# A change to a kernel

A Trainium2 kernel in raw Bass. Each change is traced through the code before it is run; then its result is given, and at the end why.

## The inputs

From the reference program:

~~~python
D_MODEL = 1024
BATCH = 1
SEQ = 512
DEPTH = 2
CHUNK = 64
Q_BLOCK = 128
EPS = 1e-6
SSD_HEAD_DIM = 64
SSD_WIDTH = D_MODEL // 2
SSD_HEADS = SSD_WIDTH // SSD_HEAD_DIM
SSD_GROUPS = 2
SSD_STATE = 64
CONV_WIDTH = 4
XBC_WIDTH = SSD_WIDTH + 2 * SSD_GROUPS * SSD_STATE
POOL_WINDOWS = (2, 4, 8, 16)
POOL_GROUPS = len(POOL_WINDOWS)
POOL_WIDTH = D_MODEL // 4
POOL_GROUP_DIM = POOL_WIDTH // POOL_GROUPS
SB_HEAD_DIM = 64
SB_WIDTH = D_MODEL // 4
SB_HEADS = SB_WIDTH // SB_HEAD_DIM
MIX_WIDTH = SSD_WIDTH + POOL_WIDTH + SB_WIDTH
IN_WIDTH = SSD_WIDTH + XBC_WIDTH + SSD_HEADS + POOL_WIDTH + 3 * SB_WIDTH
PEER_HEADS = 8
PEER_TOPK = 16
N_KEYS = 128
N_EXPERTS = N_KEYS * N_KEYS
PEER_QDIM = 256
PEER_HALF = PEER_QDIM // 2
PEER_BLOCK = 128
kernel_name = "hybrid_ssd_pool_stickbreak_peer"
_drawn_inputs = setup_inputs
def setup_inputs(seed: int = 0):
    key = jax.random.key(seed)
    ks = jax.random.split(key, 22)
    L, D = DEPTH, D_MODEL
    f32 = jnp.float32
    nrm = jax.random.normal
    dt0 = jnp.exp(jax.random.uniform(ks[9], (L, SSD_HEADS), f32,
                                     float(np.log(1e-3)), float(np.log(1e-1))))
    return {
        'x': nrm(ks[0], (BATCH, SEQ, D), f32),
        'c': nrm(ks[1], (BATCH, D), f32),
        'ada_w': nrm(ks[2], (L, D, 6 * D), f32) * (0.5 * D ** -0.5),
        'ada_b': nrm(ks[3], (L, 6 * D), f32) * 0.01,
        'mix_norm_g': 1.0 + 0.05 * nrm(ks[4], (L, D), f32),
        'ffn_norm_g': 1.0 + 0.05 * nrm(ks[5], (L, D), f32),
        'w_in': nrm(ks[6], (L, D, IN_WIDTH), f32) * D ** -0.5,
        'conv_w': nrm(ks[7], (L, CONV_WIDTH, XBC_WIDTH), f32) * CONV_WIDTH ** -0.5,
        'conv_b': nrm(ks[8], (L, XBC_WIDTH), f32) * 0.01,
        'dt_bias': dt0 + jnp.log(-jnp.expm1(-dt0)),
        'a_log': jnp.log(jax.random.uniform(ks[10], (L, SSD_HEADS), f32, 1.0, 16.0)),
        'd_skip': 1.0 + 0.05 * nrm(ks[11], (L, SSD_HEADS), f32),
        'ssd_norm_g': 1.0 + 0.05 * nrm(ks[12], (L, SSD_WIDTH), f32),
        'pool_w': nrm(ks[13], (L, POOL_GROUPS, POOL_GROUP_DIM, POOL_GROUP_DIM), f32) * POOL_GROUP_DIM ** -0.5,
        'pool_scale': 1.0 + 0.1 * nrm(ks[14], (L, POOL_WIDTH), f32),
        'w_out': nrm(ks[15], (L, MIX_WIDTH, D), f32) * MIX_WIDTH ** -0.5,
        'peer_wq': nrm(ks[16], (L, D, PEER_HEADS * PEER_QDIM), f32) * D ** -0.5,
        'peer_keys': nrm(ks[17], (L, PEER_HEADS, 2, N_KEYS, PEER_HALF), f32) * PEER_HALF ** -0.5,
        'peer_u': nrm(ks[18], (L, N_EXPERTS, D), f32) * D ** -0.5,
        'peer_v': nrm(ks[19], (L, N_EXPERTS, D), f32),
        'final_norm_g': 1.0 + 0.05 * nrm(ks[20], (D,), f32),
    }
def setup_inputs(seed=0):
    import zlib
    import numpy as np
    out = dict(_drawn_inputs(seed))
    spreads = {}
    factors = {'conv_b': 3.489}
    for name, (base, spread) in spreads.items():
        noise = np.random.default_rng([zlib.crc32(name.encode()), seed]).standard_normal(out[name].shape)
        drawn = base * np.exp(spread * noise) if base else spread * noise
        out[name] = jnp.asarray(drawn.astype(out[name].dtype))
    for name, factor in factors.items():
        out[name] = (out[name] * factor).astype(out[name].dtype)
    return out
~~~

## The kernel

This version passes the check below. Parts that the changes do not touch are left out, as marked.

~~~python
from contextlib import ExitStack
import concourse.bass as bass
from concourse import mybir
F32 = mybir.dt.float32
F32R = mybir.dt.float32r
F16 = mybir.dt.float16
BF16 = mybir.dt.bfloat16
U32 = mybir.dt.uint32
ALU = mybir.AluOpType
ACT = mybir.ActivationFunctionType
AX = mybir.AxisListType
P = 128
# ... lines 13 to 15 left out
T = 512
NT = T // P
EPS = 1e-6
HEADS = 8
HD = 64
SB_HEADS = 4
XS0, B0, C0, XP0, Z0, Q0, K0, V0 = 0, 4, 5, 6, 8, 12, 13, 14
PAIR = 4
# ... lines 24 to 27 left out
N_Q = 16
N_KEYS = 128
OUT0 = N_IN
WQ0 = OUT0 + N_OUT
U0 = WQ0 + N_Q
EV0 = U0 + N_KEYS
# ... lines 34 to 40 left out
ADA_GROUPS = ADA_COLS // T
# ... lines 42 to 44 left out
FIRST_ADA = (0, 2, 1, 4, 3, 6, 5, 7)
assert sorted(FIRST_ADA) == list(range(KT))
SEGS = 16
PH = 8
TOPK = 16
HK = PH * TOPK
# ... lines 51 to 55 left out
EXTRA = 32
SLOTS = P // EXTRA
TG = P + EXTRA
TD = T - TG
RAWS = 3
GROUP = 4
GROUPS = N_KEYS // GROUP
GKEPT = 2
GWIDE = 64
GSTORED = 4
GCHUNK = (TD - GKEPT * GWIDE) // GSTORED
GSPILL = GSTORED * GCHUNK
QUAD = 4
QUADS = TD // QUAD
CHUNK_FIRST = [c * GCHUNK // QUAD for c in range(GSTORED)] + [(GSPILL + c * GWIDE) // QUAD for c in range(GKEPT + 1)]
assert GCHUNK % QUAD == 0 and GSPILL + GKEPT * GWIDE == TD and CHUNK_FIRST[-1] == QUADS
def chunk_of(q):
    c = max(c for c in range(GSTORED + GKEPT) if CHUNK_FIRST[c] <= q)
    return c, q - CHUNK_FIRST[c]
# ... lines 75 to 100 stand in the diff
    return [(c, part) for c in range(GSTORED) for part in range(STORES)
            if CHUNK_FIRST[c + 1] - 1 in quads_of(n - part)]
assert sum(len(stores_of(n)) for n in range(N_KEYS)) == GSTORED * STORES
HELD = GROUP
# ... lines 105 to 108 left out
UG = HK + EXTRA
GATHERS = 2 * UG
EARLY_GATHERS = (0, 6, 7, 7)
EARLY = sum(EARLY_GATHERS)
AHEAD = 30
AHEAD_SLOTS = 12
AHEAD_FROM = 4
AHEAD_SET = 4
POOL_GATHER_AT = [11, 12, 13, 14, 15, 16, 17, 18, 19, 20, 21, 22, 23, 24, 25, 26, 27, 28, 29, 30, 31, 33, 34, 35, 37, 38]
U_GATHERS = [0] * N_KEYS
# ... lines 119 to 129 stand in the diff
PARAMS = [("ada_b", 48), ("g_mix", KT), ("g_ffn", KT), ("conv_w", 24), ("conv_b", 6), ("ssd_g", 4),
          ("pool_scale", 2), ("d_skip", 4), ("dt_bias", HEADS), ("a_log", HEADS),
          ("w_dt", KT * HEADS), ("pool_w", 2 * P)]
PCOL = {}
_c = 0
for _n, _w in PARAMS:
    PCOL[_n] = (_c, _w)
# ... lines 137 to 142 left out
assert [c for n in range(N_Q - 1) for c in chunks_of(n)] == list(range(GAP_ADA, ADA_CHUNKS))
# ... lines 144 to 151 left out
class Steps:
    def __init__(self, eng, sem, settled=None):
        self.eng, self.sem, self.settled, self.n = eng, sem, settled, 0
    def settle(self):
        self.eng.sem_inc(self.settled, 1)
    def mark(self, ins):
        ins.then_inc(self.sem, 1)
        self.n += 1
        return self.n
    def link(self, ins):
        ins.then_inc(self.sem, 1)
        self.n += 1
        self.eng.wait_ge(self.sem, self.n)
def build(nc, xT, cT, final_g, adaw, wst, params, keysT, u_0, u_1, v_0, v_1, g_dram, a_dram, outT):
    u_rows, v_rows = (u_0, u_1), (v_0, v_1)
    ctx = ExitStack()
    with ctx:
        def sb(name, shape, dt=F32, where=ctx):
            return where.enter_context(nc.sbuf_tensor(name, shape, dt))
        def sem(name):
            return ctx.enter_context(nc.semaphore(name))
# ... lines 173 to 177 left out
        iota = sb("iota", [P, P])
# ... lines 179 to 278 left out
        arg.append(raw_rows[:, 0:WA])
        zs += [raw_rows[:, WA:2 * WA], raw_rows[:, 2 * WA:3 * WA]]
        nlk.append(pj[:, Z0:Z0 + 4, :].rearrange("p a t -> p (a t)")[:, 0:WA])
# ... lines 282 to 287 left out
            return tile.rearrange("p (a b) -> p a b", b=2 * P)[:, 0:5:2, 0:P], tile[:, O4[3]:O4[3] + P]
        router = ExitStack()
        sb("r_pad", [P, N_IN * PJW], where=router)
        sb("r_h32", [P, KT * T], where=router)
# ... lines 292 to 298 stand in the diff
        topi = sb("topi", [P, NT, SEGS, TOPK], where=router)
        act_out = sb("act_out", [P, 2, 2, TD], where=router)
        ring = sb("ring", [P, RING, D], where=router)
        coef = sb("coef", [P, 2, TD], where=router)
        sb("r_coef", [P, D - 2 * TD], where=router)
        gidx = sb("gidx", [P, UG], U32, where=router)
        ggate = sb("ggate", [P, UG], where=router)
        gact = sb("gact", [P, UG], where=router)
        gcoef = sb("gcoef", [P, UG], where=router)
        router.close()
        r2 = ExitStack()
        i16 = sb("i16", [P, 2, NT, TOPK], U32, where=r2)
# ... lines 311 to 315 left out
        bestp = sb("bestp", [P, PH, TOPK], U32, where=r2)
        posu = sb("posu", [P, 2, HK], U32, where=r2)
        pick = sb("pick", [P, HK, TOPK], where=r2)
        route = sb("route", [P, 3, HK], where=r2)
# ... lines 320 to 343 stand in the diff
            return stages[:, c % 2, :, :].rearrange("p e t -> p (e t)")[:, 0:N_KEYS * GCHUNK].rearrange("p (e t) -> p e t", e=N_KEYS)
        ex = ExitStack()
        gates = [sb(f"gates{s}", [P, GSTORED, GROUP, GCHUNK], where=ex) for s in range(2)]
        sb("ex_to_gates", [P, 18432 - 2 * GSTORED * GROUP * GCHUNK], where=ex)
        act_in = [sb(f"act_in{s}", [P, 2, 2, TD], where=ex) for s in range(2)]
        c_hi_first = sb("c_hi_first", [P, 2, TD], F32R, where=ex)
        c_lo_first = sb("c_lo_first", [P, 1, TD], F32R, where=ex)
# ... lines 351 to 367 left out
        bank = [banks[:, i, :] for i in range(8)]
# ... lines 369 to 461 left out
        s_scv = sem("key_scores_taken")
        s_shift = sem("gate_exponent_ready")
        s_gexp = sem("gate_exp_ready")
# ... lines 465 to 471 stand in the diff
        s_gidx = sem("gather_rows_known")
        s_xtr = sem("extra_rows_spread")
        s_gidx2 = sem("extra_gather_rows_known")
# ... lines 475 to 509 left out
        def _(sp):
            sp.dma_start(cond[:, :], cT).then_inc(s_cin, 16)
            for h in range(2):
                half = slice(h * KT // 2, (h + 1) * KT // 2)
                sp.dma_start(x[:, half, :], xT[:, half, :]).then_inc(s_in[h], 16)
# ... lines 515 to 520 left out
            def store_act(l, p):
                sp.wait_ge(s_taken, l * TAKEN + p * 2 + (U0 + 4))
                sp.dma_start(a_dram[p // 2, :, p % 2, :, :], act_out[:, p % 2, :, :]).then_inc(s_ast[p % 2], 16)
            def load_acts(l, g):
                s = g % 2
                if g >= 3:
                    sp.wait_ge(s_cp, l * N_KEYS + (g - 1) * GROUP)
# ... lines 528 to 530 left out
            def load_gates(l, g):
                s = g % 2
                rows = row_of(g * GROUP)
                if g >= 2:
                    sp.wait_ge(s_cp, l * N_KEYS + (g - 1) * GROUP)
                sp.dma_start(gates[s][:, :, :, :],
                             g_dram[:, :, rows:rows + GROUP, :].rearrange("c p b t -> p c b t")
                             ).then_inc(s_gin[s], 16)
# ... lines 539 to 545 left out
            for l in range(LAYERS):
                for n in range(0 if l > 0 else RAWS, STREAM):
                    if l + 1 < LAYERS and n == U0 + 4:
                        sp.wait_ge(s_rhs, (l + 1) * RHS_PARTS)
                        sp.dma_start(par[:, :], params[l + 1]).then_inc(s_par, 16)
                    if n == OUT0 + 5:
                        sp.wait_ge(s_ymix, l * 2 + 2)
                        sp.dma_start(keys[:, :, :], keysT[l]).then_inc(s_keys, 16)
                    if n == U0 + GATE1 + 8:
                        for s in range(2):
                            sp.wait_ge(s_gst[s], (l + 1) * (GSTORED // 2) * STORES * 16)
                        sp.wait_ge(s_gv, (l + 1) * QUADS + 2)
                        load_acts(l, 1)
                    if n == U0 + GATE1 + 10:
                        load_gates(l, 0)
                    if n == U0 + GATE1 + 14:
                        load_gates(l, 1)
                    if n == EV0 + 2:
                        load_acts(l, 2)
                    if EV0 + 6 <= n < STREAM - 2 and (n - EV0 + 2) % GROUP == 0:
                        if n > EV0 + 6:
                            load_acts(l, (n - EV0 + 2) // GROUP)
                        load_gates(l, (n - EV0 + 2) // GROUP)
                    load_w(l, n)
                    if U0 + 6 <= n < EV0 + 6 - HELD and n % 2 == 0:
                        store_act(l, (n - U0 - 6) // 2)
# ... lines 572 to 576 left out
        def _(pool):
# ... lines 578 to 610 left out
            def lo(l, n):
# ... lines 612 to 614 left out
                pool.tensor_tensor(w_lo[g % 2][:, :, :].rearrange("p a b -> p (a b)"), w_raw[:, g % RAWS, :],
                                   w_hi[g % 2][:, :, :].rearrange("p a b -> p (a b)").bitcast(F32),
                                   ALU.subtract).then_inc(s_wl, 1)
# ... lines 618 to 647 left out
        def _(act):
            steps = Steps(act, s_act)
            def hi(l, n):
# ... lines 651 to 656 left out
                nc.scalar.activation(w_hi[g % 2][:, :, :].rearrange("p a b -> p (a b)"), w_raw[:, g % RAWS, :],
                                     ACT.Copy).then_inc(s_wh, 1)
            def norm_square(k):
                nc.scalar.activation(h32[:, k, :], x[:, k, :], ACT.Square).then_inc(s_sq, 1)
            def seed_root(psum, c, eps, sem_out):
                steps.link(nc.scalar.activation(nrm[:, 0, c], psum, ACT.Ln, bias=eps))
                nc.scalar.activation(nrm[:, 2, c], nrm[:, 0, c], ACT.Exp, scale=-0.5).then_inc(sem_out, 1)
# ... lines 664 to 673 left out
            def ada_rows(at, i):
# ... lines 675 to 678 left out
                nc.scalar.activation(row_place(n), bank[ADA_BANK[at][i]][:, :], ACT.Copy).then_inc(s_arow, 1)
            act.wait_ge(s_cin, 16)
            nc.scalar.activation(tiny[:, 0, 0:KT], cond[:, :], ACT.Silu).then_inc(s_cond, 1)
            for l in range(LAYERS):
# ... lines 683 to 706 left out
                def att_exps(h):
# ... lines 708 to 713 left out
                    nc.scalar.activation(ez[h % 2][:, :], ez[h % 2][:, :], ACT.Exp, scale=-1.0).then_inc(s_ez, 1)
# ... lines 715 to 717 left out
                def keep_high(h):
                    act.wait_ge(s_nlk, l * 4 + h + 1)
                    nc.scalar.activation(nlk_hi[h][:, :], nlk[h % 2][:, :], ACT.Copy).then_inc(s_nh, 1)
                def tile_copy(n):
                    scale = HD ** -0.5 if n in (Q0, Q0 + PAIR) else 1.0
                    nc.scalar.activation(pj[:, n, PAD:PJW], bank[n % 2][:, :], ACT.Copy, scale=scale).then_inc(s_taken, 1)
                for n in range(N_IN - 1):
# ... lines 725 to 735 left out
                    if n == 2:
                        act.wait_ge(s_dtg, l + 1)
                        nc.scalar.activation(dt_part, bank[4][:, :], ACT.Copy).then_inc(s_dtp, 1)
# ... lines 739 to 765 left out
                nc.scalar.activation(hH[:, 4:6, :], mixed[:, 4:6, :], ACT.Copy).then_inc(s_hh, 1)
                act.wait_ge(s_vt, l + 1)
                for j in range(2):
                    ins = nc.scalar.activation(v_tok[:, :, j * P:(j + 1) * P],
                                               bank[5 + j][:, :].rearrange("p (t c) -> p t c", t=NT), ACT.Copy)
                ins.then_inc(s_vtv, 1)
# ... lines 772 to 774 left out
                for g in range(2):
                    act.wait_ge(s_ymix, l * 2 + g + 1)
                    nc.scalar.activation(hH[:, 2 * g:2 * g + 2, :], mixed[:, 2 * g:2 * g + 2, :], ACT.Copy).then_inc(s_hh, 1)
# ... lines 778 to 789 left out
                nc.scalar.activation(hH[:, 6, :], mixed[:, 6, :], ACT.Copy).then_inc(s_hh, 1)
# ... lines 791 to 796 left out
                nc.scalar.activation(hH[:, 7, :], mixed[:, 7, :], ACT.Copy).then_inc(s_hh, 1)
# ... lines 798 to 800 left out
                for k in range(KT - 1):
                    act.wait_ge(s_taken, l * TAKEN + OUT0 + k + 3)
                    norm_square(k)
                    if k == 3:
                        hi(l, WQ0)
# ... lines 806 to 808 left out
                hi(l, WQ0 + 1)
                normed_hi(l, 1)
                for n in range(N_Q):
                    s = n % 2
                    hi(l, WQ0 + n + 2)
                    act.wait_ge(s_sc, l * N_Q + n + 1)
                    nc.scalar.activation(qT[:, s, :], bank[s][:, :], ACT.Copy).then_inc(s_taken, 1)
                    if n == N_Q - 1:
                        nc.scalar.preload_act_table_set("gelu_and_others")
                    if l == 0 and n in (5, 9):
                        ada_rows(1, (n - 5) // 4)
# ... lines 820 to 825 stand in the diff
                        act.wait_ge(s_ast[p % 2], (l * (GROUPS - 1) + p // 2) * 16)
                    nc.scalar.activation(act_out[:, p % 2, n % 2, :], bank[n % 2][:, 0:TD], ACT.Gelu).then_inc(s_taken, 1)
                    if n == ROW_STOP[3] + 1:
                        act.wait_ge(s_htr2, l + 1)
                        for h in range(2):
                            nc.scalar.activation(htok2[:, h * T:(h + 1) * T], bank[3 + h][:, :], ACT.Copy).then_inc(s_htv, 1)
                    if n in EXP_AT:
                        act.wait_ge(s_shift, l * NT + EXP_AT.index(n) + 1)
                        nc.scalar.activation(bestv[:, :, :], bestv[:, :, :], ACT.Exp).then_inc(s_gexp, 1)
                    for tt in range(2, NT + 1):
                        if n != ROW_STOP[tt] + 1:
# ... lines 837 to 845 stand in the diff
                            act.wait_ge(s_gst[c % 2], (l * (GSTORED // 2) + c // 2) * STORES * 16)
# ... lines 847 to 854 stand in the diff
                        act.wait_ge(s_gv, l * QUADS + CHUNK_FIRST[c + 1] + 2)
                        act.dma_start(g_dram[c][:, e, :].rearrange("p e t -> p (e t)"),
                                      gate_home(c)[:, e, :].rearrange("p e t -> p (e t)")).then_inc(s_gst[c % 2], 16)
                    if n >= N_KEYS - 2:
                        b = n - (N_KEYS - 2)
                        act.wait_ge(s_cp, l * N_KEYS + b + 1)
                        nc.scalar.activation(c_hi[b], coef[:, b, :], ACT.Copy).then_inc(s_chi, 1)
                act.wait_ge(s_gd, l * GATHERS + UG)
                nc.scalar.activation(gcoef[:, :], gact[:, :], ACT.Gelu).then_inc(s_ga, 1)
                for b in range(N_KEYS):
                    if b + 2 < N_KEYS:
                        act.wait_ge(s_cp, l * N_KEYS + b + 3)
                        nc.scalar.activation(c_hi[(b + 2) % GROUP], coef[:, b % 2, :], ACT.Copy).then_inc(s_chi, 1)
                    if b < N_KEYS - 1:
                        hi(l, EV0 + b + 2)
# ... lines 870 to 875 left out
        def _(pe):
            mm = nc.tensor.matmul
# ... lines 878 to 928 left out
            for l in range(LAYERS):
                def ada_chunk(at, c):
# ... lines 931 to 934 left out
                    first, final = 0, KT - 1
                    if n < KT:
                        first, final = FIRST_ADA[0], FIRST_ADA[-1]
# ... lines 938 to 943 left out
                def modulation(at, i, b):
# ... lines 945 to 947 left out
                    for m in range(T // P):
                        ins = mm(out[:, m, :], row_place(n)[:, m * P:(m + 1) * P], ident[:, 0:P:P // ADA_GROUPS], start=True, stop=True)
                    ins.then_inc(s_adam, 1)
# ... lines 951 to 991 left out
                def decay_sums():
                    pe.wait_ge(s_dta, l + 1)
                    mm(bank[5][:, 64:96], tri_le[:, :], tiny[:, 7, :], start=True, stop=True)
                    mm(bank[5][:, 96:128], ones[:, :], tiny[:, 7, :], start=True, stop=True).then_inc(s_acs, 1)
# ... lines 996 to 1128 left out
                def att_sums(h, rows=range(NT)):
# ... lines 1130 to 1134 left out
                    for i in rows:
                        b, o = ATT_BANK[h % 2][i]
                        for j in range(i, NT):
                            sign = neg_ge[:, :] if j == i else neg_ge[:, 0:1].broadcast_to([P, P])
                            out, part = bank[b][:, o + (j - i) * P:o + W4[i]], slice(O4[j], O4[j] + W4[j])
# ... lines 1140 to 1293 left out
                for tt in range(2, NT + 1):
# ... lines 1295 to 1299 left out
                        extra_rhs()
                    route_rows(tt - 1)
                    with pe.Fori(ROW_STOP[tt] // 2 + 1, ROW_STOP[tt + 1] // 2 if tt < NT else GATE0 // 2) as i:
                        for j in range(2):
# ... lines 1304 to 1315 stand in the diff
                    for j in range(tiles):
# ... lines 1317 to 1331 stand in the diff
                    for j in range(2):
                        u_tile(i * 2 + j, j)
                def v_block(b, j, first=False, final=False):
                    pe.wait_ge(s_wh, l * STREAM + b + (EV0 + 1))
                    pe.wait_ge(s_wl, l * STREAM + b + (EV0 + 1))
                    pe.wait_ge(s_coef, l * N_KEYS + b + 1)
                    for k in (2, 3, 4, 5, 6, 7, 0, 1) if first else range(KT):
                        if first and k < 2:
                            pe.wait_ge(s_taken, l * TAKEN + TAKEN + 1 + k)
                        for w, c in ((w_hi, c_hi), (w_hi, c_lo), (w_lo, c_hi)):
                            last = mm(bank[k][:, TG:T], w[j % 2][:, k, :], c[j],
                                      start=(first and w is w_hi and c is c_hi), stop=(final and w is w_lo))
# ... lines 1344 to 1351 left out
                pe.wait_ge(s_gv, l * QUADS + QUADS + 2)
# ... lines 1353 to 1364 left out
        def _(dve):
# ... lines 1366 to 1368 left out
            def lo(l, n):
# ... lines 1370 to 1375 left out
                v.tensor_tensor(w_lo[g % 2][:, :, :].rearrange("p a b -> p (a b)"), w_raw[:, g % RAWS, :],
                                w_hi[g % 2][:, :, :].rearrange("p a b -> p (a b)").bitcast(F32),
                                ALU.subtract).then_inc(s_wl, 1)
# ... lines 1379 to 1382 left out
            def normed(m):
                dve.wait_ge(s_root, m + 1)
                inv_root(bank[3][:, 0:P], D, slice(0, P)).then_inc(s_nroot, 1)
            def modulated(l, which):
# ... lines 1387 to 1394 left out
                for k in range(KT):
                    dve.wait_ge(s_hh, l * HI_PARTS + (which * (KT + 5) + k + 1))
                    v.scalar_tensor_tensor(hL[:, k, :], h32[:, k, :], mod[:, 3 * which, k:k + 1],
                                           hH[:, k, :].bitcast(F32), ALU.add, ALU.subtract).then_inc(s_rhs, 1)
# ... lines 1399 to 1401 left out
            for j, p0, w in ((0, 0, 2), (0, 64, 4), (1, 0, 8), (1, 64, 16)):
                ins = v.tensor_scalar(inv_count[p0:p0 + 64, j, :], inv_count[p0:p0 + 64, j, :], float(w), None, ALU.min)
            ins.then_inc(s_const, 1)
# ... lines 1405 to 1411 left out
            part = [tiny[:, 1 + i, 0:TOPK] for i in range(3)]
# ... lines 1413 to 1430 left out
            for l in range(LAYERS):
# ... lines 1432 to 1442 left out
                for k in range(KT):
                    ins = v.tensor_scalar(h32[:, k, :], h32[:, k, :], mod[:, 0, k:k + 1], None, ALU.add)
                ins.then_inc(s_h32, 1)
# ... lines 1446 to 1484 left out
                def decay_diffs():
# ... lines 1486 to 1488 left out
                    v.tensor_tensor(q(10), bank[5][:, 96:128], q(8), ALU.subtract).then_inc(s_acv, 1)
# ... lines 1490 to 1496 left out
                def cb_masked():
                    for g in range(2):
                        dve.wait_ge(s_cb, l * 2 + g + 1)
                        v.tensor_tensor(cbm[:, g, :, :], bank[5 - 2 * g][:, :].rearrange("p (t c) -> p t c", t=NT),
                                        tri_le[:, :].unsqueeze(1).broadcast_to([P, NT, P]), ALU.mult).then_inc(s_cbv, 1)
# ... lines 1502 to 1518 left out
                def scan_matrix(tt):
# ... lines 1520 to 1523 left out
                    for g in range(2):
                        dve.wait_ge(s_exp, l * 8 + tt * 2 + g + 1)
                        v.tensor_tensor(smat[:, g, :].rearrange("p (h c) -> p h c", h=4),
                                        seg[:, g, :].rearrange("p (h c) -> p h c", h=4),
                                        cbm[:, g, tt, :].unsqueeze(1).broadcast_to([P, 4, P]), ALU.mult).then_inc(s_sm, 1)
                def scan_taken(tt):
                    dve.wait_ge(s_y, l * NT + tt + 1)
                    if tt < NT - 1:
                        for g in range(2):
# ... lines 1533 to 1535 left out
                            if tt == 0:
                                ins = v.tensor_copy(st, gain)
                            else:
                                total = tiny[r, 13, tt * HEADS + 4 * g:tt * HEADS + 4 * g + 4].unsqueeze(2).broadcast_to([64, 4, HD])
                                link(v.tensor_tensor(st, st, total, ALU.mult))
                                ins = v.tensor_tensor(st, st, gain, ALU.add)
                            if g == 1:
                                ins.then_inc(s_st, 1)
                    if tt == 0:
                        v.tensor_copy(y_tok[:, tt, :], bank[3][:, :]).then_inc(s_yv, 1)
                    else:
                        for g in range(2):
                            c = slice(g * 256, (g + 1) * 256)
                            ins = v.tensor_tensor(heads(y_tok[:, tt, c]), heads(bank[4 + g][:, c]),
# ... lines 1550 to 1552 left out
                def zs_from(h, places, rows):
                    for i in rows:
                        b, o = places[i]
                        ins = v.tensor_copy(zs[h][:, O4[i]:O4[i] + W4[i]], bank[b][:, o:o + W4[i]])
# ... lines 1557 to 1561 left out
                for n in range(N_IN):
# ... lines 1563 to 1582 left out
                    if n == 13:
                        dve.wait_ge(s_pm, l + 1)
                        for j in range(2):
                            ins = v.tensor_scalar(mixed[:, 4 + j, :], bank[2 + 4 * j][:, :], pcol("pool_scale")[:, j:j + 1], None, ALU.mult)
                        ins.then_inc(s_pmv, 1)
# ... lines 1588 to 1611 left out
                    if n == 11:
                        link(v.tensor_tensor(pool_a[:, 1, 15:], pool_c[:, 1, 15:], pool_c[:, 1, 7:PJW - 8], ALU.add))
                        for p0, j, src in ((0, 1, pool_c), (64, 1, pool_a)):
                            ins = averaged(p0, j, src)
                        link(ins)
                        v.tensor_tensor(pooled[:, :, :], pooled[:, :, :], xp[:, :, PAD:], ALU.subtract).then_inc(s_pool, 1)
# ... lines 1618 to 1637 left out
                def keep_low(h):
                    dve.wait_ge(s_nh, l * 2 + h - 1)
                    v.tensor_tensor(nlk_lo[h][:, :], nlk[h % 2][:, :], nlk_hi[h][:, :].bitcast(F32), ALU.subtract).then_inc(s_nl, 1)
# ... lines 1641 to 1655 left out
                def y_root():
                    dve.wait_ge(s_yroot, l + 1)
                    inv_root(bank[1][:, 0:2 * P], 2 * P, slice(P, 3 * P)).then_inc(s_ynroot, 1)
                def y_normed(g):
                    dve.wait_ge(s_yrows, l * 2 + g + 1)
                    for j in (2 * g, 2 * g + 1):
                        ins = v.scalar_tensor_tensor(mixed[:, j, :], xbc[:, j, :], ssd_g[:, j:j + 1],
                                                     bank[g][:, :], ALU.mult, ALU.mult)
                    ins.then_inc(s_ymix, 1)
                def mixed_low(part, a, b):
                    dve.wait_ge(s_hh, l * HI_PARTS + (KT + part))
# ... lines 1667 to 1746 left out
                v.tensor_copy(htok2[:, :].rearrange("p (k s j) -> p k s j", k=KT, s=SLOTS),
                              h32[:, :, P:TG].unsqueeze(2).broadcast_to([P, KT, SLOTS, EXTRA])).then_inc(s_hsh, 1)
# ... lines 1749 to 1756 left out
                for n in range(N_Q + 1):
                    first = second = 0
                    if n < N_Q - 1:
                        lo(l, WQ0 + n + 3)
                    if n < N_Q:
                        dve.wait_ge(s_sc, l * N_Q + n + 3)
                        steps.settle()
                        first = mark(each(lambda tt: v.max(topv[:, tt, n, 0:8], scored(n, tt))))
                    if n >= 2:
                        dve.wait_ge(s_dve, listed)
                        first = mark(index_rows(n - 2))
# ... lines 1768 to 1771 left out
                    if n < N_Q:
                        dve.wait_ge(s_dve, first)
# ... lines 1774 to 1790 left out
                def gather_v(k):
                    n = l * GATHERS + UG + k
                    dve.wait_ge(*gather_sem(l, UG + k))
                    row = gather_slot(l, UG + k)
                    acc = vacc if k < HK else vacc2
                    if k in (0, HK):
                        ins = v.tensor_scalar(acc[:, :], row, gcoef[:, k:k + 1], None, ALU.mult)
                    else:
                        dve.wait_ge(s_gd, n)
                        ins = v.scalar_tensor_tensor(acc[:, :], row, gcoef[:, k:k + 1], acc[:, :],
                                                     ALU.mult, ALU.add)
                    ins.then_inc(s_gd, 1)
                def one_hots(q):
# ... lines 1804 to 1825 stand in the diff
                top_at = bank[5][:, HK:HK + PH]
                step_at = bank[5][:, 2 * HK:3 * HK].rearrange("p (h k) -> p h k", h=PH)
                row_at = bank[5][:, 3 * HK:4 * HK].rearrange("p (h k) -> p h k", h=PH)
                full = [P, PH, TOPK, TOPK]
# ... lines 1830 to 1832 left out
                def first_rows(tt):
# ... lines 1834 to 1836 left out
                    link(v.tensor_tensor(step_at[:, :, 1:TOPK], ti[:, :, 0, 1:TOPK], row_at[:, :, 0:TOPK - 1], ALU.subtract))
                    v.tensor_copy(row_at, ti[:, :, 1, :])
                def candidates(tt):
# ... lines 1840 to 1842 left out
                    for a, b, w in PAIR_BOXES:
                        box = [P, PH, b - a, w]
                        ins = v.tensor_tensor(cand[:, :, o:o + (b - a) * w].rearrange("p h (a b) -> p h a b", b=w),
# ... lines 1846 to 1855 left out
                def shifted():
                    link(v.tensor_copy(top_at, bestv[:, :, 0]))
                    v.tensor_tensor(bestv[:, :, :], bestv[:, :, :], top_at.unsqueeze(2).broadcast_to([P, PH, TOPK]),
                                    ALU.subtract).then_inc(s_shift, 1)
# ... lines 1860 to 1873 left out
                def picked(tt, a):
                    at, of, op, rows = ((first_at, pair_start[:, :], ALU.is_ge, step_at),
# ... lines 1876 to 1878 left out
                    for ranks, w in boxes:
                        box = [P, PH, 8, w]
                        ins = v.tensor_tensor(pk4[:, :, ranks, 0:w], by_rank(at)[:, :, ranks].unsqueeze(3).broadcast_to(box),
                                              of[:, 0:w].unsqueeze(1).unsqueeze(1).broadcast_to(box), op)
                    link(ins)
                    for ranks, w in boxes:
                        ins = v.tensor_tensor(pk4[:, :, ranks, 0:w], pk4[:, :, ranks, 0:w],
# ... lines 1886 to 1889 left out
                    for ranks, w in boxes:
                        ins = v.reduce_sum(by_rank(route[:, a, :])[:, :, ranks], pk4[:, :, ranks, 0:w], AX.X)
                    link(ins)
                def gated(tt):
# ... lines 1894 to 1896 left out
                    gate = ggate[:, 0:HK] if tt == 0 else route[:, 2, :]
                    ins = v.tensor_tensor(gate.rearrange("p (h k) -> p h k", h=PH), bestv[:, :, :],
# ... lines 1899 to 1903 left out
                    else:
                        ins.then_inc(s_rt, 1)
# ... lines 1906 to 1941 left out
                def coefs(b):
# ... lines 1943 to 1947 left out
                    if g == 0:
                        dve.wait_ge(s_taken, l * TAKEN + U0 + 2 + e + 1)
# ... lines 1950 to 1954 left out
                    v.tensor_tensor(coef[:, b % 2, 0:GSPILL].rearrange("p (c t) -> p c t", c=GSTORED),
                                    act[:, 0:GSPILL].rearrange("p (c t) -> p c t", c=GSTORED),
                                    gates[s][:, :, j, :], ALU.mult)
                    v.tensor_tensor(coef[:, b % 2, GSPILL:TD].rearrange("p (c t) -> p c t", c=GKEPT),
                                    act[:, GSPILL:TD].rearrange("p (c t) -> p c t", c=GKEPT),
                                    stages[:, :, e, :], ALU.mult).then_inc(s_cp, 1)
                def coef_low(b):
                    dve.wait_ge(s_chi, l * N_KEYS + b + 1)
                    v.tensor_tensor(c_lo[b % GROUP], coef[:, b % 2, :], c_hi[b % GROUP].bitcast(F32),
                                    ALU.subtract).then_inc(s_coef, 1)
                k = EARLY
                assert gathered == EARLY
# ... lines 1967 to 1984 stand in the diff
                        coefs(n - (N_KEYS - 2))
                    lo(l, U0 + n + 2)
                    if n >= N_KEYS - 2:
                        coef_low(n - (N_KEYS - 2))
                assert k == UG
# ... lines 1990 to 2082 left out
~~~

## The check

Each version is built for the chip and then run in the instruction-level simulator with its race detector on. The run must end, and the outputs must be finite and agree with the reference within bounds. A version can fail by a data race, a semaphore race, a deadlock, NaN or inf, wrong values, a read of memory that it has not written, or a refusal by the build. The simulator fills memory that was never written with NaN and refuses most reads of bytes that still belong to an earlier tile.

## Change 1, to the kernel above

~~~diff
--- before.py
+++ after.py
@@ -75,26 +75,29 @@
 ROW_STOP = {2: 20, 3: 28, 4: 38}
 EXP_AT = (6, 13, 21, 30)
 GATE0 = 42
-GATE1 = 102
-GATE_LOOP = 8
-OH_SLOTS = 4
+GATE1 = N_KEYS - 2
+GATE_LOOP = 6
+GATE_LOOPS = 13
+OH_SLOTS = 3
 EXPONENT = 0x7F800000
 MANTISSA = 0x007FFFFF
 GATE_UP = 12
 GATE_ONE = (127 + GATE_UP) << 23
 PARTS_AT = 2 * P - EXTRA
-PARTS1 = GATE0 + 8
 POOL_LO0 = U0 + 2
 GATHER0 = 37
 POOL_LO1 = U0 + GATHER0 + 2
 def quads_of(n):
+    i = n - GATE0
+    alone = GATE_LOOPS * GATE_LOOP
     if not GATE0 <= n < GATE1:
         return []
-    i = n - GATE0
-    first = i // 2 * 3 + i % 2
-    return [q for q in ([first] if i % 2 == 0 else [first, first + 1]) if q < QUADS]
+    if i < alone:
+        return [i]
+    extra = QUADS - (GATE1 - GATE0)
+    first = alone + 2 * min(i - alone, extra) + max(i - alone - extra, 0)
+    return [first, first + 1] if i - alone < extra else [first]
 assert [q for n in range(N_KEYS) for q in quads_of(n)] == list(range(QUADS))
-assert quads_of(PARTS1 + 1)[-1] * QUAD < PARTS_AT
 STORES = 4
 STORE_KEYS = N_KEYS // STORES
 def stores_of(n):
@@ -119,11 +122,10 @@
 for _n in range(GATHER0, GATE0):
     U_GATHERS[_n] = 2
 assert EARLY + sum(U_GATHERS) == AHEAD and len(POOL_GATHER_AT) <= AHEAD and POOL_GATHER_AT[-1] < GATHER0 + 2
-for _n in range(GATE0, GATE1):
-    U_GATHERS[_n] = 2 if len(quads_of(_n + 1)) < 2 and (_n - GATE0) // 2 % 5 not in (1, 3) else 1
-for _n in range(GATE1, N_KEYS - 1):
-    U_GATHERS[_n] = 2
-U_GATHERS[GATE1 + 1] = 3
+for _n in range(GATE0, N_KEYS - 1):
+    U_GATHERS[_n] = 1 if _n % 2 or len(quads_of(_n + 1)) > 1 or _n == N_KEYS - 2 else 2
+for _n in range(GATE0 + 7, N_KEYS, 10):
+    U_GATHERS[_n] += UG - EARLY - sum(U_GATHERS) > 0 and U_GATHERS[_n] == 1 and len(quads_of(_n + 1)) == 1
 assert sum(U_GATHERS) + EARLY == UG and U_GATHERS[N_KEYS - 1] == 0, (UG - EARLY, sum(U_GATHERS))
 V_GATHERS = [0] + [2 if _b % 4 == 3 or _b in (33, 65, 97) else 1 for _b in range(1, N_KEYS - 1)] + [0]
 assert sum(V_GATHERS) == UG, sum(V_GATHERS)
@@ -292,7 +294,8 @@
         sb("r_nrm", [P, 4 * T], where=router)
         keys = sb("keys", [P, SEGS, N_KEYS], where=router)
         qT = sb("qT", [P, 2, T], where=router)
-        idxT = sb("idxT", [P, 3, TD], where=router)
+        route_at = sb("route_at", [P, QUADS, 2, QUAD, 2], F16, where=router)
+        gate_pow = sb("gate_pow", [P, TD], where=router)
         spread = sb("spread", [P, P], where=router)
         sb("r_idx", [P, 3 * TG - P], where=router)
         topv = sb("topv", [P, NT, SEGS, TOPK], where=router)
@@ -320,24 +323,21 @@
         gsum = sb("gsum", [P, 2, PH], where=r2)
         r2.close()
         r3 = ExitStack()
-        onea = [sb(f"onea{s}", [P, QUAD, 2, P], F16, where=r3) for s in range(2)]
-        oneb = [sb(f"oneb{s}", [P, QUAD, P], BF16, where=r3) for s in range(2)]
-        sb("r3_low", [P, 2048 - 1536], where=r3)
+        oneh = [sb(f"oneh{s}", [P, 4, QUAD, P], F16, where=r3) for s in range(2)]
         stages = sb("stages", [P, 2, N_KEYS, GWIDE], where=r3)
         iota16 = sb("iota16", [P, P], F16, where=r3)
-        gate16 = sb("gate16", [P, 2 * 112], F16, where=r3)
-        sb("r3_idx", [P, 19904 - 18432 - 64 - 112], where=r3)
-        gate_hi = sb("gate_hi", [P, TD], where=r3)
-        onea += [sb(f"onea{s}", [P, QUAD, 2, P], F16, where=r3) for s in range(2, OH_SLOTS)]
-        oneb += [sb(f"oneb{s}", [P, QUAD, P], BF16, where=r3) for s in range(2, OH_SLOTS)]
-        gate_lo = sb("gate_lo", [P, TD], where=r3)
+        sb("r3_idx", [P, 20256 - 18432 - 64], where=r3)
+        oneh.append(sb("oneh2", [P, 4, QUAD, P], F16, where=r3))
+        gate_parts = sb("gate_parts", [P, QUADS, 2, QUAD, 2], F16, where=r3)
         r3.close()
-        gate_pow = idxT[:, 2, :]
+        mantissa = stages[:, 0, 0:4, :].rearrange("p e t -> p (e t)")[:, 0:PARTS_AT]
         def gather_slot(l, k):
             if k < AHEAD:
                 i = AHEAD_FROM + k % AHEAD_SLOTS
                 return stages[:, i // 8, :, :].rearrange("p e t -> p (e t)")[:, i % 8 * D:(i % 8 + 1) * D]
             return ring[:, (l * (GATHERS - AHEAD) + k - AHEAD) % RING, :]
+        def by_expert(l, q):
+            return bank[2 + q % 2][:, :].rearrange("p (t e) -> p e t" if l == 0 else "p (e t) -> p e t", t=QUAD)
         def gate_home(c):
             if c >= GSTORED:
                 return stages[:, c % 2, :, :]
@@ -465,7 +465,9 @@
         s_rt = sem("route_ready")
         s_rtt = sem("route_transposed")
         s_idx = sem("route_rows_ready")
-        s_oh = sem("one_hots_ready")
+        s_eq = sem("one_hots_ready")
+        s_bp = sem("gate_powers_in")
+        s_oh = sem("gate_parts_in")
         s_hsh = sem("gather_rhs_shifted")
         s_htr = sem("gather_rhs_transposed")
         s_htv = sem("gather_rhs_ready")
@@ -820,6 +822,13 @@
                 if l == 0:
                     ada_rows(1, 2)
                 for n in range(N_KEYS):
+                    for q in quads_of(n):
+                        act.wait_ge(s_eq, l * QUADS + q + 1)
+                        for t in range(QUAD):
+                            at = q * QUAD + t
+                            oh = oneh[q % OH_SLOTS][:, 1, t, :]
+                            ins = nc.scalar.activation(oh.bitcast(BF16), oh, ACT.Copy, scale=gate_pow[:, at:at + 1])
+                        ins.then_inc(s_bp, 1)
                     hi(l, U0 + n + 2)
                     p = n // 2
                     if n % 2 == 0 and l * GROUPS + p // 2 > 0:
@@ -837,9 +846,13 @@
                             continue
                         act.wait_ge(s_rtt, l * (NT - 1) + tt - 1)
                         t0 = EXTRA if tt == 2 else 0
-                        nc.scalar.activation(idxT[:, :, (tt - 2) * P - EXTRA + t0:(tt - 1) * P - EXTRA],
-                                             bank[2][:, 0:3 * P].rearrange("p (a b) -> p a b", a=3)[:, :, t0:P],
-                                             ACT.Copy).then_inc(s_idx, 1)
+                        t1 = (tt - 1) * P - EXTRA
+                        c = slice(t1 - P + t0, t1)
+                        for a in range(2):
+                            of = bank[2][:, a * P + t0:(a + 1) * P].rearrange("p (q t) -> p q t", t=QUAD)
+                            nc.scalar.activation(route_at[:, c.start // QUAD:c.stop // QUAD, a, :, :],
+                                                 of.unsqueeze(3).broadcast_to([P, (P - t0) // QUAD, QUAD, 2]), ACT.Copy)
+                        nc.scalar.activation(gate_pow[:, c], bank[2][:, 2 * P + t0:3 * P], ACT.Copy).then_inc(s_idx, 1)
                     for q in quads_of(n):
                         c, i = chunk_of(q)
                         if i == 0 and c >= 2:
@@ -847,8 +860,7 @@
                         home = gate_home(c)
                         act.wait_ge(s_gm, l * QUADS + q + 1)
                         nc.scalar.activation(
-                            home[:, :, i * QUAD:(i + 1) * QUAD].rearrange("p e t -> p t e"),
-                            bank[2 + q % 2][:, :].rearrange("p (t e) -> p t e", t=QUAD),
+                            home[:, :, i * QUAD:(i + 1) * QUAD], by_expert(l, q),
                             ACT.Copy, scale=2.0 ** -GATE_UP).then_inc(s_gv, 1)
                     for c, part in stores_of(n):
                         e = slice(part * STORE_KEYS, (part + 1) * STORE_KEYS)
@@ -1304,12 +1316,12 @@
                             u_tile(i * 2 + j, j)
                 pe.wait_ge(s_idx, l * (NT - 1) + NT - 1)
                 steps.settle()
-                per = GATE_LOOP // 2 * 3
+                per = GATE_LOOP
                 def gate_quad(u):
+                    oh = oneh[u % OH_SLOTS]
                     for t in range(QUAD):
-                        out = bank[2 + u % 2][:, t * P:(t + 1) * P]
                         for part in range(2):
-                            last = mm(out, onea[u % OH_SLOTS][:, t, part, :], oneb[u % OH_SLOTS][:, t, :],
+                            last = mm(by_expert(l, u)[:, :, t], oh[:, 2 + part, t, :], oh[:, 1, t, :].bitcast(BF16),
                                       start=(part == 0), stop=(part == 1))
                     last.then_inc(s_gm, 1)
                 def gate_tiles(i, tiles):
@@ -1317,15 +1329,17 @@
                         u_tile(i * GATE_LOOP + (GATE0 + j), j % 2)
                         for u in quads_of(GATE0 + j):
                             pe.wait_ge(s_oh, l * QUADS + u + 1 + i * per)
+                            pe.wait_ge(s_bp, l * QUADS + u + 1 + i * per)
                             pe.wait_ge(s_gv, l * QUADS + u + 1 + i * per)
                             gate_quad(u)
-                loops = (GATE1 - GATE0) // GATE_LOOP
+                loops = GATE_LOOPS
                 with pe.Fori(0, loops) as i:
                     gate_tiles(i, GATE_LOOP)
                 for n in range(GATE0 + loops * GATE_LOOP, GATE1):
                     u_tile(n, n % 2)
                     for u in quads_of(n):
                         pe.wait_ge(s_oh, l * QUADS + u + 1)
+                        pe.wait_ge(s_bp, l * QUADS + u + 1)
                         pe.wait_ge(s_gv, l * QUADS + u + 1)
                         gate_quad(u)
                 with pe.Fori(GATE1 // 2, N_KEYS // 2) as i:
@@ -1804,22 +1818,28 @@
                     n = l * QUADS + q
                     if n >= OH_SLOTS:
                         dve.wait_ge(s_gm, n - OH_SLOTS + 1)
-                    for t in range(QUAD):
-                        at = slice(q * QUAD + t, q * QUAD + t + 1)
-                        for part, gate in enumerate((gate_hi, gate_lo)):
-                            v.tensor_scalar(onea[q % OH_SLOTS][:, t, part, :], iota16[:, :], idxT[:, 0, at], gate[:, at],
-                                            ALU.is_equal, ALU.mult)
-                        ins = v.tensor_scalar(oneb[q % OH_SLOTS][:, t, :], iota16[:, :], idxT[:, 1, at], gate_pow[:, at],
-                                              ALU.is_equal, ALU.mult)
-                    ins.then_inc(s_oh, 1)
-                def gate_parts(c):
-                    half = gate16[:, 0:c.stop - c.start]
-                    link(v.tensor_scalar(gate_lo[:, c].bitcast(U32), gate_pow[:, c].bitcast(U32), MANTISSA, GATE_ONE,
+                    full = [P, 2 * QUAD, P // 2, 2]
+                    v.tensor_tensor(oneh[q % OH_SLOTS][:, 0:2, :, :].rearrange("p a t (e two) -> p (a t) e two", two=2),
+                                    iota16[:, :].rearrange("p (e two) -> p e two", two=2).unsqueeze(1).broadcast_to(full),
+                                    route_at[:, q, :, :, :].rearrange("p a t two -> p (a t) two").unsqueeze(2).broadcast_to(full),
+                                    ALU.is_equal).then_inc(s_eq, 1)
+                def scaled_one_hots(q):
+                    dve.wait_ge(s_eq, l * QUADS + q + 1)
+                    oh = oneh[q % OH_SLOTS]
+                    full = [P, 2, QUAD, P // 2, 2]
+                    v.tensor_tensor(oh[:, 2:4, :, :].rearrange("p a t (e two) -> p a t e two", two=2),
+                                    oh[:, 0, :, :].rearrange("p t (e two) -> p t e two", two=2).unsqueeze(1).broadcast_to(full),
+                                    gate_parts[:, q, :, :, :].unsqueeze(3).broadcast_to(full),
+                                    ALU.mult).then_inc(s_oh, 1)
+                def parts_of(c):
+                    q = slice(c.start // QUAD, c.stop // QUAD)
+                    of = mantissa[:, 0:c.stop - c.start]
+                    pairs = of.rearrange("p (q t) -> p q t", t=QUAD).unsqueeze(3).broadcast_to([P, q.stop - q.start, QUAD, 2])
+                    link(v.tensor_scalar(of.bitcast(U32), gate_pow[:, c].bitcast(U32), MANTISSA, GATE_ONE,
                                          ALU.bitwise_and, ALU.bitwise_or))
-                    link(v.tensor_copy(half, gate_lo[:, c]))
+                    link(v.tensor_copy(gate_parts[:, q, 0, :, :], pairs))
                     v.tensor_scalar(gate_pow[:, c].bitcast(U32), gate_pow[:, c].bitcast(U32), EXPONENT, None, ALU.bitwise_and)
-                    v.tensor_copy(gate_hi[:, c], half)
-                    link(v.tensor_tensor(gate_lo[:, c], gate_lo[:, c], half, ALU.subtract))
+                    link(v.tensor_tensor(gate_parts[:, q, 1, :, :], pairs, gate_parts[:, q, 0, :, :], ALU.subtract))
                 first_at = bank[5][:, 0:HK]
                 second_at = first_at.rearrange("p (h k) -> p h k", h=PH)
                 col_at = bank[5][:, HK:2 * HK]
@@ -1967,18 +1987,20 @@
                 dve.wait_ge(s_htv, 2 * l + 2)
                 dve.wait_ge(s_wl, l * STREAM + POOL_LO1)
                 for n in range(GATHER0, N_KEYS):
+                    if n == GATHER0:
+                        v.tensor_copy(iota16[:, :], iota[:, :])
+                        dve.wait_ge(s_idx, l * (NT - 1) + NT - 2)
+                        parts_of(slice(0, PARTS_AT))
+                    if n == GATE0 - 1:
+                        dve.wait_ge(s_idx, l * (NT - 1) + NT - 1)
+                        parts_of(slice(PARTS_AT, TD))
+                    for q in quads_of(n + 1):
+                        one_hots(q)
                     for _ in range(U_GATHERS[n]):
                         gather_u(k)
                         k += 1
-                    if n == GATHER0:
-                        v.tensor_copy(iota16[:, :], iota[:, :])
-                        dve.wait_ge(s_idx, l * (NT - 1) + NT - 2)
-                        gate_parts(slice(0, PARTS_AT))
-                    if n == PARTS1:
-                        dve.wait_ge(s_idx, l * (NT - 1) + NT - 1)
-                        gate_parts(slice(PARTS_AT, TD))
                     for q in quads_of(n + 1):
-                        one_hots(q)
+                        scaled_one_hots(q)
                     if n == N_KEYS - 2:
                         dve.wait_ge(s_gv, (l + 1) * QUADS + 2)
                     if n >= N_KEYS - 2:
~~~

### Trace

1. The hunks in order.
 - Constants: `GATE1` 102 → 126, `GATE_LOOP` 6, `GATE_LOOPS` 13, `OH_SLOTS` 3, new `quads_of`, no `PARTS1`.
 - `U_GATHERS` is redistributed.
 - Router memory: `idxT` becomes `route_at` (F16) plus `gate_pow`.
 - r3 memory: `oneh` x3, `gate_parts`, and `mantissa` inside `stages`; new `by_expert` over banks 2 and 3.
 - Semaphores: `s_eq` and `s_bp` are new, `s_oh` is kept.
 - ACT: scales one-hots in place, fills `route_at`/`gate_pow`, copies gates out through `by_expert`.
 - PE: reads `oneh`, waits on `s_bp`, runs 13 loops of 6.
 - DVE: one batched compare, one batched multiply, `parts_of`.
 - DVE loop: preparation moves before the gathers.

2. Table arithmetic. TG = 160, TD = 352, QUADS = 88. `alone` = 78 and `extra` = 88 - 84 = 4. Tile 42 gives [0], tile 119 gives [77], tiles 120 to 123 give [78,79], [80,81], [82,83], [84,85], tile 124 gives [86] and tile 125 gives [87]. The assert over `range(QUADS)` holds. Chunk ends 13, 27, 41, 55 fall at tiles 55, 69, 83, 97, so the last store comes at 100 and the `stores_of` assert holds.

3. Gather counts. Tiles 37 to 41 give 10. Over 42..126 there are 85 tiles and 43 even ones; 126, 120 and 122 stay at 1, so the sum is 85 + 40 = 125. The step-10 loop adds one each at 49, 59, 69, 79, 89, then the budget is 0. 10 + 130 + 20 = 160 = UG. The assert holds.

4. r3 memory. Each `oneh` is 4*4*128 F16 = 1024 words, two fill 2048, and `stages` ends at 18432 as before. `route_at` is 88*2*4*2 F16 = 704 words, and with `gate_pow` 352 it makes the 1056 of `idxT`. Does `mantissa` at words 2048..2271 hit a live r2 tensor? `route` comes after `bestp` 128, `posu` 256, `pick` 2048 and `i16` 128, so it starts at 2560 or later. The words fall in `bestp` and `posu`, whose uses are on DVE before tile 37. Gathers ahead use `stages` from slot 4, word 4096. Closed as far as printed.

5. One-hot pipeline, quad 0. DVE at n = 41 runs `one_hots(0)` into slot 0 and raises `s_eq` to 1. `scaled_one_hots(0)` waits for `s_eq` 1, reads part 0 and writes parts 2 and 3. ACT at n = 42 waits for `s_eq` 1 and rewrites part 1 only. The parts are disjoint. PE waits for `s_oh`, `s_bp` and `s_gv`. Slot reuse at quad 3 waits for `s_gm` 1, and that matmul followed both writers' counts. In the loop, `per` = 6 is a multiple of 3 slots and 2 banks, so the slot and bank chosen in Python stay right; tile 60, trip 3, uses quad 18 in slot 0 and bank 2. At the seam, 78 % 3 = 0. The last quad, 87, uses slot 0 and bank 3.

6. Pairs at tile 120: DVE at n = 119 issues `one_hots(78)`, `one_hots(79)`, then scales both. `one_hots(79)` (slot 1) needs `s_gm` 77, from quad 76 in tile 118. DVE reaches the later quads without needing any quad it has not already scaled. No cycle here.

7. `by_expert`: for layer 0 the output is contiguous per t, for layer 1 it has step 4. `start=True` for each t clears the bank's bits, as the Trainium skill's PSUM page says, but both parts of one t are issued before the next t, so earlier sums keep their data. Output and `home[:, :, i*4:i*4+4]` are both [P,128,4]. ACT writes BF16 into SBUF, so the PSUM width rule does not apply. PE reads F16 against BF16, as before.

8. The multiply has view [P,2,4,64,2]. The output is one contiguous run; `gate_parts` merges to [8,64,2] since 8 = 4*2; the first input is [2 (step 0), 512]. Each fits three free dims after merging. Whether the builder merges them is not printed, so a refusal stays possible but not shown.

9. `GATE1` has readers outside the diff. On SP: `if n == U0 + GATE1 + 8` (`load_acts(l, 1)`), `+ 10` (`load_gates(l, 0)`), `+ 14` (`load_gates(l, 1)`). N_KEYS = 128 and EV0 = U0 + 128. Before: U0+110, U0+112, U0+116, all ahead of EV0. Now: U0+134 = EV0+6, U0+136 = EV0+8, U0+140 = EV0+12.

10. SP by hand in layer 0 with the new numbers.
 - n = EV0+2: `load_acts(l, 2)`; g = 2, so no `s_cp` wait. It now goes ahead of the `s_gv` wait that used to precede it.
 - n = EV0+6: the `s_gst` and `s_gv` waits and `load_acts(l, 1)`, then the block `EV0 + 6 <= n` with (6+2) % 4 = 0 calls `load_gates(l, 2)`.
 - `load_gates(l, 2)`: g >= 2, so `sp.wait_ge(s_cp, l * N_KEYS + (g - 1) * GROUP)` asks for `s_cp` >= 4.
 - n = EV0+8: `load_gates(l, 0)` would be issued only here.

11. Who raises `s_cp` to 4? Only `coefs(0..3)`, each reading `gates[s][:, :, j, :]` of group 0, held in `gates[0]`. The only printed fill of `gates[0]` for group 0 is `load_gates(l, 0)`, with `.then_inc(s_gin[s], 16)`. Lines 1943 to 1947, where the wait on `s_gin` belongs, are left out. A DMA read by DVE is ordered here by its completion semaphore, so the passing kernel holds such a wait before the read. Then `coefs(0)` at DVE n = 126 waits for the load at EV0+8, which sits on SP behind a wait for `s_cp` 4. The cycle is closed on every schedule.

12. Can SP avoid reaching it? `load_w` with RAWS = 3 slots makes it worse: ACT at n = 126 does `hi` for EV0 and then waits `s_cp` >= 1, so the weight loads stop near EV0+4, still before EV0+6. Either way group 0's gates are never issued. The `s_gv` wait is not the blocker: ACT can drain quad 87 at n = 125.

13. The early `load_acts(l, 2)`: it writes `act_in[0]`, words 18432..19839, over `iota16` at 18432..18495. `one_hots(87)` at DVE n = 124 is the last reader of `iota16`, and DVE's `lo` for U0+126 comes after it in the same trip. SP reaches EV0+2 after `load_w(EV0+1)`, whose slot held U0+126, but that wait is left out. By the old padding, `gate_pow` likely occupies 19552..19903; quads 86 and 87 read its columns 344..351, past 19839. A race here is possible but not shown.

14. Ranking. Certain on every schedule: the group 0 gate load is ordered behind a wait for coefficients that need it. Less likely: a builder objection to the five-dim view, or a race from the early activation load. The one-hot pipeline itself closes. The forecast is a hang at the end of the first layer's U phase, with DVE waiting in `coefs(0)`.

Verdict before the run: it deadlocks (chance of passing: 5 in 100).

### Result

The version failed with a data race.

~~~text
RaceCondition: Single-core race (core 0)
WRITE(act_in0) without proper synchronization with prior op READ(gate_pow) which is Activation instruction #888, but this WRITE is only synchronized with Activation instructions through #885. The current op is SDMA packets on HWDGE queue of SP (qSPDynamicHW) engines 0,1,2,3,4,5,6,7,8,9,10,11,12,13,14,15 (#245 on engine 0).
Prior Instruction I-6948 : ACT Activation wait:S[one_hots_ready]>=88 out=[dt.bfloat16@oneh0_set+512:[[2048, 128], [1, 128]]] in=[dt.float16@oneh0_set+512:[[2048, 128], [1, 128]], 0, dt.float32@gate_pow_set+348:[[352, 128], [1, 1]], 0] func=ActivationFunctionType.Copy 
Current Instruction I-701 :  SP DMACopy wait:S[act_stored1]>=32 out=[dt.float32@act_in0_set:[[1408, 128], [1, 1408]]] in=[dt.float32@activations_set+180224:[[1408, 128], [1, 1408]]] queue=qSPDynamicHW mode=Copy oob_is_err=True cce_op=AluOpType.bypass single_packet=False ant_dge_precooked=True  update:S[act_in0]+=16
~~~

## Trying a fix

Step 13 found this race and step 10 its order: SDMA #245 writes `act_in0`, waiting only for `act_stored1` 32, while Activation #888 reads `gate_pow+348`, quad 87, synchronised through #885. The `GATE1`-relative SP waits must precede that load; `EV0` also cures step 11's cycle.

~~~diff
--- before.py
+++ after.py
@@ -554,12 +554,10 @@
                         sp.wait_ge(s_ymix, l * 2 + 2)
                         sp.dma_start(keys[:, :, :], keysT[l]).then_inc(s_keys, 16)
-                    if n == U0 + GATE1 + 8:
+                    if n == EV0:
                         for s in range(2):
                             sp.wait_ge(s_gst[s], (l + 1) * (GSTORED // 2) * STORES * 16)
                         sp.wait_ge(s_gv, (l + 1) * QUADS + 2)
                         load_acts(l, 1)
-                    if n == U0 + GATE1 + 10:
                         load_gates(l, 0)
-                    if n == U0 + GATE1 + 14:
                         load_gates(l, 1)
                     if n == EV0 + 2:
~~~

At `EV0` the full `s_gv` count follows every reader of `gate_pow`, `iota16` and `oneh`, so both activation loads and both gate loads are safe. Weights through U0+127 are already requested, enough for ACT to drain quad 87 at n = 125; the store of p = 61 is needed only at n = 126. Group 0's gates now precede the `s_cp` 4 wait. The remaining risk is layer 1's stepped PSUM output or a left-out dependency. Chance of passing: 84 in 100.

The patched version passed the check.

The pass confirms that the moved waits order the `act_in0` load after the scale reads; it does not prove the cycle of step 11, which no run reached, and the patched version was not run on a chip.

"Step 13 found this race" is false: it placed columns 344..351 "past 19839". "waiting only for `act_stored1` 32" names just the instruction's own wait. The patch cures the fault but also holds `load_w(l, EV0)` behind the full `s_gv` wait, which the race alone does not require.

## Why change 1 failed

A write by the new owner of bytes must be ordered after the last use by the old one on another engine, by a wait of its own or through other waits. Here that use is ACT's read of its scale column. Before the change the full `s_gv` wait stood at U0+110, ahead of `load_acts(l, 2)`, and `s_gv` follows the quad's matmul, which now waits on `s_bp`. The rule comes from the code's reuse of addresses. A chip could be harmed too: ACT may read activations as its scale, depending on timing.

The trace in hindsight. Step 13 had the right pair and dismissed it: "`gate_pow` likely occupies 19552..19903; quads 86 and 87 read its columns 344..351, past 19839". If the router layout ends `r_idx` at 20256, as the `r3_idx` filler does, subtracting `r_idx` 352 and `spread` 128 puts `gate_pow` at 19424..19775. Column 348 is then word 19772, inside `act_in0`. The step's base was 128 words too high, the size of `spread`; the reported race bears out the overlap. Step 10 had already noted that the load "now goes ahead of the `s_gv` wait".

Step 14 ranked a later stall first. By step 12 itself SP gets past EV0+2 before stopping, so the race is met earlier.

The hang of steps 10 to 12, with group 0's gates issued at EV0+8 behind `s_cp >= 4`, is likely real, but no run reached it. The patched version lacks it: `load_gates(l, 0)` stands at `EV0`, ahead of that wait.

To carry over. When a constant that places a producer's last step also places the wait guarding memory reuse, list every later load that relied on that wait. Compute both tensors' word ranges from all the fillers and tensors between them before calling them disjoint.
